# A change to a kernel

A Trainium2 kernel in raw Bass. Each change is traced through the code before it is run; then its result is given, and at the end why.

## The inputs

From the reference program:

~~~python
D_MODEL = 1024
BATCH = 1
SEQ = 512
DEPTH = 2
HEAD_DIM = 64
N_Q_HEADS = 8
N_KV_HEADS = 2
GROUP = N_Q_HEADS // N_KV_HEADS
WINDOW = 128
ATTN_BLOCK = 128
ROPE_THETA = 500000.0
ROT_DIM = HEAD_DIM // 4
ATTN_WIDTH = N_Q_HEADS * HEAD_DIM
KV_WIDTH = N_KV_HEADS * HEAD_DIM
MLSTM_HEADS = 4
MLSTM_HEAD_DIM = D_MODEL // 8
MLSTM_WIDTH = MLSTM_HEADS * MLSTM_HEAD_DIM
MLSTM_CHUNK = 128
CONV_WIDTH = D_MODEL // 2
CONV_K = 3
N_BRANCH = 3
BRANCH_WIDTH = 512
D_FF = 2816
LN_EPS = 1e-5
ALPHA = (2.0 * DEPTH) ** 0.25
BETA = (8.0 * DEPTH) ** -0.25
NEG_INF = -1e30
SIZES = (ATTN_WIDTH, KV_WIDTH, KV_WIDTH,
         MLSTM_WIDTH, MLSTM_WIDTH, MLSTM_WIDTH, MLSTM_WIDTH, MLSTM_HEADS, MLSTM_HEADS,
         CONV_WIDTH, CONV_WIDTH, CONV_WIDTH,
         N_BRANCH * D_MODEL)
P_IN = sum(SIZES)
kernel_name = "hybrid_swa_mlstm_shortconv_macaron_deepnorm"
_drawn_inputs = setup_inputs
def setup_inputs(seed: int = 0) -> dict:
    key = jax.random.key(seed)
    ks = jax.random.split(key, 16)
    nrm = jax.random.normal
    x = nrm(ks[0], (BATCH, SEQ, D_MODEL), jnp.float32)
    positions = (jnp.arange(SEQ, dtype=jnp.int32)[None, :] +
                 jax.random.randint(ks[1], (BATCH, 1), 0, 1024, dtype=jnp.int32))
    w_in = nrm(ks[2], (DEPTH, D_MODEL, P_IN), jnp.float32) * D_MODEL ** -0.5
    b_in = nrm(ks[3], (DEPTH, P_IN), jnp.float32) * 0.02
    f_off = sum(SIZES[:8])
    b_in = b_in.at[:, f_off:f_off + MLSTM_HEADS].add(jnp.linspace(3.0, 6.0, MLSTM_HEADS, dtype=jnp.float32))
    attn_sinks = nrm(ks[4], (DEPTH, N_Q_HEADS), jnp.float32) * 0.5
    mlstm_norm_w = 1.0 + 0.02 * nrm(ks[5], (DEPTH, MLSTM_WIDTH), jnp.float32)
    conv_w = nrm(ks[6], (DEPTH, CONV_K, CONV_WIDTH), jnp.float32) * CONV_K ** -0.5
    w_branch = nrm(ks[7], (DEPTH, N_BRANCH, BRANCH_WIDTH, D_MODEL), jnp.float32) * (BRANCH_WIDTH ** -0.5 * BETA)
    w_out = nrm(ks[8], (DEPTH, D_MODEL, D_MODEL), jnp.float32) * (D_MODEL ** -0.5 * BETA)
    ffn1_w_gu = nrm(ks[9], (DEPTH, D_MODEL, 2 * D_FF), jnp.float32) * D_MODEL ** -0.5
    ffn1_w_down = nrm(ks[10], (DEPTH, D_FF, D_MODEL), jnp.float32) * (D_FF ** -0.5 * BETA)
    ffn2_w_gu = nrm(ks[11], (DEPTH, D_MODEL, 2 * D_FF), jnp.float32) * D_MODEL ** -0.5
    ffn2_w_down = nrm(ks[12], (DEPTH, D_FF, D_MODEL), jnp.float32) * (D_FF ** -0.5 * BETA)
    ln_w = 1.0 + 0.02 * nrm(ks[13], (DEPTH, 3, D_MODEL), jnp.float32)
    ln_b = 0.02 * nrm(ks[14], (DEPTH, 3, D_MODEL), jnp.float32)
    return {"x": x, "positions": positions, "w_in": w_in, "b_in": b_in,
            "attn_sinks": attn_sinks, "mlstm_norm_w": mlstm_norm_w, "conv_w": conv_w,
            "w_branch": w_branch, "w_out": w_out,
            "ffn1_w_gu": ffn1_w_gu, "ffn1_w_down": ffn1_w_down,
            "ffn2_w_gu": ffn2_w_gu, "ffn2_w_down": ffn2_w_down,
            "ln_w": ln_w, "ln_b": ln_b}
def setup_inputs(seed=0):
    import zlib
    import numpy as np
    out = dict(_drawn_inputs(seed))
    spreads = {}
    factors = {'attn_sinks': 51.794, 'mlstm_norm_w': 34.887}
    for name, (base, spread) in spreads.items():
        noise = np.random.default_rng([zlib.crc32(name.encode()), seed]).standard_normal(out[name].shape)
        drawn = base * np.exp(spread * noise) if base else spread * noise
        out[name] = __import__('jax').numpy.asarray(drawn.astype(out[name].dtype))
    for name, factor in factors.items():
        out[name] = (out[name] * factor).astype(out[name].dtype)
    return out
~~~

## The kernel

This version passes the check below. Parts that the changes do not touch are left out, as marked.

~~~python
from contextlib import ExitStack
import concourse.bass as bass
import numpy as np
from concourse import mybir
F32 = mybir.dt.float32
F32R = mybir.dt.float32r
I32 = mybir.dt.int32
ALU = mybir.AluOpType
ACT = mybir.ActivationFunctionType
AX = mybir.AxisListType
P = 128
SEQ, D, DEPTH = 512, 1024, 2
KD = D // P
DFF = 2816
KF = DFF // P
NB = SEQ // P
HD = 64
NQ, NKV = 8, 2
MH = 4
ROT = HD // 4
THETA = 500000.0
WB = 512
KB = WB // P
EPS = 1e-5
ALPHA = (2.0 * DEPTH) ** 0.25
NEG = -1e30
P_IN = 7432
TWO_PI = 2.0 * np.pi
C_AQ, C_AK, C_AV, C_MQ = 0, 512, 640, 768
C_MO, C_IF, C_CX = 2304, 2816, 2824
C_GATE = C_CX + 3 * WB
B_Q, B_K, B_MQ, B_MK, B_MO, B_CX, B_CC, B_CB, B_G = 0, 4, 6, 10, 18, 22, 26, 30, 34
PAR_NW = 58
PAR_CONV = PAR_NW + 4
PAR_SINK = PAR_CONV + 12
NPAR = PAR_SINK + 8
K_ID, K_ONE, K_MASK, K_PREV, K_OWNT, K_PREVT, K_MT, K_FREQ = 0, 128, 256, 384, 512, 640, 768, 896
K_HALF_PI = 897
K_EPS = K_HALF_PI + 1
NCONST = K_EPS + 1
S_FFN = KF + 12
S_MIX = 40
S_LAYER = 2 * S_FFN + S_MIX
HALF = D // 2
N_VG = P + 8 + 256
N_ROWS = P + 8 + WB
GROUPS_FFN = ((0, 4), (4, 4), (8, 4), (12, 4), (16, 4), (20, 2)), ((0, 2), (2, 4), (6, 4), (10, 4), (14, 4), (18, 4))
GROUPS_OUT = ((0, 4), (4, 4)), ((0, 4), (4, 4))
NORMS = 3 * DEPTH
BRANCH_ORDER = (2, 0, 1)
def build(nc, xT, x_in, positions, w_in, w_branch, w_out, gu1, down1, gu2, down2, ln_w, ln_b, par_in, const_in, bias_in, out):
    ctx = ExitStack()
    with ctx:
        base = (nc.sbuf_base + 127) // 128 * 128
        top = [base]
        def at(name, shape, dt, offset):
            return nc.alloc_sbuf_tensor_at(name, shape, dt, offset=offset)
        def place(name, shape, dt=F32):
            size = int(np.prod(shape[1:])) * 4
            t = at(name, shape, dt, top[0])
            top[0] += (size + 31) // 32 * 32
            return t
        KB1 = 1024
        x_at = top[0]
        x = place("x", [P, KD, SEQ])
        xt = at("xt", [P, NB, D], F32, x_at)
        xh = place("xh", [P, KD, SEQ], F32R)
        xl = place("xl", [P, KD, SEQ], F32R)
# ... lines 69 to 74 left out
        def big(name, kb, shape, dt=F32):
            return at(name, shape, dt, big_at + int(kb * KB1))
        q = big("q", 0, [P, 4, SEQ])
        kT = big("kT", 8, [P, SEQ])
# ... lines 79 to 81 left out
        kh = big("kh", 52.25, [P, SEQ], F32R)
        vtok = big("vtok", 10, [P, NB, P])
        mq = big("mq", 12, [P, MH, SEQ])
        mk = big("mk", 20, [P, MH, SEQ])
# ... lines 86 to 92 left out
        ropetmp = big("ropetmp", 86, [P, SEQ])
        convtmp = big("convtmp", 86, [P, SEQ])
        og = big("og", 44.25, [P, 4, SEQ])
        yCl = big("yCl", 0, [P, 4, SEQ], F32R)
        yCh = big("yCh", 60.25, [P, 4, SEQ], F32R)
        yAl = big("yAl", 0, [P, 4, SEQ], F32R)
        yAh = big("yAh", 60.25, [P, 4, SEQ], F32R)
        yMh = big("yMh", 36.25, [P, 4, SEQ], F32R)
        yMl = big("yMl", 52.25, [P, 4, SEQ], F32R)
        mh = [big(f"mh{i}", (12, 20)[i], [P, 4, SEQ], F32R) for i in range(2)]
        ml = [big(f"ml{i}", (28, 60.25)[i], [P, 4, SEQ], F32R) for i in range(2)]
        CS = big("CS", 8, [P, 3, P + 1])
        ytmp = big("ytmp", 10, [P, SEQ])
        x0 = big("x0", 72, [P, KD, 256])
        sx = [at(f"sx{i}", [P, 4, P], F32, x_at + 2 * KB1 * i) for i in range(2)]
        pT = at("pT", [P, 2, SEQ], F32, x_at + 8 * KB1)
        const = place("const", [P, NCONST])
        cosT = place("cosT", [P, SEQ])
        sinT = place("sinT", [P, SEQ])
        par_all = place("par_all", [P, DEPTH, NPAR])
        kbias = place("kbias", [P, MH])
        cols = place("cols", [P, 5, 16])
        gates = place("gates", [P, 2, 16])
        gi, gf = gates[:, 0, :], gates[:, 1, :]
        gs = place("gs", [P, 16])
        mx = place("mx", [P, 4])
        nmx = place("nmx", [P, 4])
        es = place("es", [P, 4])
        sums = place("sums", [P, 4])
        dn = place("dn", [P, 12])
        dens = place("dens", [P, 4])
# ... lines 124 to 134 left out
        def tmp(name, kb, shape, dt=F32):
            assert t_at + int(kb * KB1) + int(np.prod(shape[1:])) * 4 <= nc.sbuf_usable_end
            return at(name, shape, dt, t_at + int(kb * KB1))
        lnw = tmp("lnw", 0, [P, D])
        lnb = tmp("lnb", 4, [P, D])
# ... lines 140 to 154 left out
        pm = [ctx.enter_context(nc.psum_tensor(f"main{i}", [P, SEQ], F32)) for i in range(4)]
        sd = ctx.enter_context(nc.psum_tensor("side", [P, 4, SEQ], F32))
        both_scores = sd[:, 0:2, :].rearrange("p b (j k) -> p (b j) k", j=2)
        prev_scores, own_scores = both_scores[:, :, 0:P], both_scores[:, :, P:2 * P]
        grows = nc.dram_tensor("grows", (DEPTH, 16, P), F32, kind="Internal").ap()
        spill = nc.dram_tensor("spill", (SEQ, D), F32, kind="Internal").ap()
        class Signal:
            def __init__(self, name, per_layer=0):
                self.sem = ctx.enter_context(nc.semaphore(name))
                self.name, self.per = name, per_layer
            def val(self, layer, count):
                assert layer * self.per + count > 0, self.name
                return layer * self.per + count
        class Order:
            def __init__(self, eng, own):
                self.eng, self.own = eng, own
                self.n, self.last = {}, None
            def up(self, sig=None):
                sig = sig or self.own
                self.n[sig] = self.n.get(sig, 0) + 1
                self.last = sig
                return sig.sem, 1
            def settle(self):
                self.eng.wait_ge(self.last.sem, self.n[self.last])
# ... lines 179 to 242 left out
        pT_ps = Signal("pT_ps", 8)
        pT_dve = Signal("pT_dve", 8)
        o_ps = Signal("o_ps", 8)
        o_used = Signal("o_used", 8)
        grows_out = Signal("grows_out")
        gb_in = Signal("gb_in", 16 * MH)
# ... lines 249 to 275 left out
        def f32(a):
            return a.bitcast(F32)
# ... lines 278 to 293 left out
        def loads_of(g):
            return {S_FFN: 3, S_FFN + 1: 3, S_FFN + 2: 2, S_FFN + 3: 2}.get(g % S_LAYER, 1)
# ... lines 296 to 299 left out
        def turn(v, t, b):
            return 8 * v - 4 + 2 * t + b + 1
        def half(n, h):
            k, c = slab_shape(n)
            return (0, k // 2 * c) if h == 0 else (k // 2 * c, k * c)
        def apart(eng):
            eng.sem_inc(passed.sem, 1)
        def pieces(n, h):
            a, b = half(n, h)
            if loads_of(n) != 2:
                return [(lambda t: t[:, a:b], lambda t: t[:, a:b])]
            def read(j):
                return lambda t: t[:, a:b].rearrange("p (k b j c) -> p k j b c", b=2, j=2, c=HD)[:, :, j]
            def write(j):
                return lambda t: t[:, a:b].rearrange("p (k j b c) -> p k j b c", j=2, b=2, c=HD)[:, :, j]
            return [(read(j), write(j)) for j in range(2)]
# ... lines 316 to 318 left out
            def load_rows(g, w, k0):
                slot = g % 2
                sp.wait_ge(w_lo.sem, 2 * g - 2)
                for h in range(2):
                    dst = raw[slot][:, 2 * N_VG * h:2 * N_VG * h + 2 * N_VG].rearrange("p (k c) -> p k c", c=N_VG)
                    at_ = 0
                    for c, n in ((C_AV, P), (C_IF, 8), (C_MQ + 1024, 256)):
                        sp.dma_start(dst[:, :, at_:at_ + n],
                                     w[:, k0 + 2 * h:k0 + 2 * h + 2, c:c + n]).then_inc(raw_in[slot][h].sem, 16)
                        at_ += n
# ... lines 329 to 342 left out
            def tiles(w, layer):
                return w[layer].rearrange("(k p) n -> p k n", p=P)
            def gate_up(g, gu, layer, j, i):
                load(g, tiles(gu, layer)[:, :, i * 256 + j * DFF:i * 256 + j * DFF + 256])
            def rows(layer, j):
                for dst, src in ((lnw, ln_w), (lnb, ln_b)):
                    sp.dma_start(dst[:, :], src[layer, j].partition_broadcast(P)).then_inc(rows_in_.sem, 16)
            def token_tile(src, t):
                return src[P * t:P * t + P, :]
# ... lines 352 to 447 left out
        def _(act):
            o = Order(act, own_act)
            def split_half(g, h):
                slot = g % 2
                if h == 0 and g >= 2:
                    act.wait_ge(slab_done.sem, g - 1)
                act.wait_ge(raw_in[slot][h].sem, arrived[g])
                for get, put in pieces(g, h):
                    ins = act.activation(put(wh[slot]), get(raw[slot]), ACT.Copy)
                ins.then_inc(*o.up(w_hi))
            def split(g):
                for h in range(2):
                    split_half(g, h)
            def high(v, t):
                for b in range(2):
                    act.wait_ge(turned.sem, turn(v, t, b))
                    act.activation(xh[:, 4 * b:4 * b + 4, P * t:P * t + P],
                                   sd[:, 2 * (t % 2) + b, :].rearrange("p (c t) -> p c t", c=4),
                                   ACT.Copy).then_inc(*o.up(xhi_ready))
            def start():
                for i in range(4):
                    some, c = slice(512 * i, 512 * i + 512), slice(2 * i, 2 * i + 2)
                    act.wait_ge(w0_in[i].sem, 16)
                    act.activation(wh[0][:, some], raw[0][:, some], ACT.Copy).then_inc(*o.up(w_hi if i % 2 else begin_hi))
                    act.wait_ge(x0_in[i].sem, 16)
                    act.activation(xh[:, c, 0:256], x0[:, c, :], ACT.Copy).then_inc(*o.up(xhi_ready))
                act.wait_ge(w1_in.sem, 16)
                act.activation(wh[1][:, 0:512], raw[1][:, 0:512], ACT.Copy).then_inc(*o.up(begin_hi))
                act.wait_ge(raw_in[1][0].sem, 16)
                act.activation(wh[1][:, 512:1024], raw[1][:, 512:1024], ACT.Copy).then_inc(*o.up(w_hi))
                split_half(1, 1)
                high(0, 2)
                high(0, 3)
            def root(L, t):
                act.wait_ge(var_ready.sem, NB * L + t + 1)
                act.activation(lsd[:, t:t + 1], lag[:, t, 1:2], ACT.Sqrt,
                               bias=const[:, K_EPS:K_EPS + 1]).then_inc(*o.up(root_ready))
# ... lines 485 to 499 left out
            def ffn(layer, f):
                n0 = layer * S_LAYER + f * (S_FFN + S_MIX)
                for i in range(KF // 2):
# ... lines 503 to 508 left out
                    for m in range(2):
                        act.wait_ge(hid_f.sem, hid_f.val(layer, 22 * f + 2 * i + m + 1))
                        act.activation(hh[:, 2 * i + m, :], hp[m][:, :], ACT.Copy).then_inc(*o.up(hid_h))
                    split(n0 + 2 * i + 3)
                if f == 0:
                    act.wait_ge(kb_ready.sem, kb_ready.val(layer, 1))
                for j in range(1, 10):
                    split(n0 + KF + j + 1)
                    if layer == 0 and f == 0 and j == 6:
                        act.wait_ge(angles_ready.sem, 1)
                        act.activation(turns[:, :], angle[:, :], ACT.Abs).then_inc(*o.up())
# ... lines 520 to 558 left out
                    act.wait_ge(decay_row.sem, decay_row.val(layer, 1))
                    act.activation(mrow[0:1, 80:96], mrow[0:1, 64:80], ACT.Exp).then_inc(*o.up())
                    act.wait_ge(g_rows.sem, g_rows.val(layer, 1))
                    act.activation(rf[:, :], rg[:, :], ACT.Exp, bias=rz[:, 0:1], scale=-1.0).then_inc(*o.up())
                    act.activation(ri[:, :], rm[:, :], ACT.Exp, scale=-1.0).then_inc(*o.up())
                    act.activation(rb[:, :], ra[:, :], ACT.Exp, bias=rz[:, 1:2]).then_inc(*o.up(exp_rows))
            def attn_exp(layer, u):
                b = sx[u % 2]
                act.wait_ge(sc_max.sem, sc_max.val(layer, u + 1))
                for j in range(4):
                    act.activation(b[:, j, :], own_scores[:, j, :], ACT.Exp, bias=nmx[:, j:j + 1], scale=float(HD) ** -0.5,
                                   accum_out=sums[:, j:j + 1])
                act.activation(es[:, :], es[:, :], ACT.Exp).then_inc(*o.up(sc_exp))
            def attn_out(layer, u):
                blk, jj = divmod(u, 2)
                act.wait_ge(o_ps.sem, o_ps.val(layer, u + 1))
                act.activation(yA[:, :, P * blk:P * blk + P].rearrange("p (g j) t -> p g j t", g=2)[:, :, jj],
                               sd[:, 3, 0:256].rearrange("p (a t) -> p a t", a=2), ACT.Copy).then_inc(*o.up(o_used))
            def mem1(layer, h):
                act.wait_ge(dm_ready.sem, dm_ready.val(layer, h + 1))
                for n in range(NB):
                    c = 4 * n + h
                    ins = act.activation(Dm[:, n, :], Dm[:, n, :], ACT.Exp, bias=cols[:, 0, c:c + 1])
                ins.then_inc(*o.up(dexp))
            def mem2(layer, h):
                act.wait_ge(m2_ps.sem, m2_ps.val(layer, h + 1))
                act.activation(numh[:, 0:3, :], sd[:, 1, 0:3 * P + 3].rearrange("p (n t) -> p n t", n=3)[:, :, 0:P], ACT.Copy)
                act.activation(numh[:, 3, :], sd[:, 3, 0:P], ACT.Copy).then_inc(*o.up(numl_ready))
            def mem3(layer, h):
                act.wait_ge(mvar.sem, mvar.val(layer, h + 1))
                act.activation(rst[:, :], rst[:, :], ACT.Sqrt).then_inc(*o.up(mstd))
            def mem4(layer, h):
                act.wait_ge(ym_ready.sem, ym_ready.val(layer, h + 1))
                act.activation(yMh[:, h, :], ytmp[:, :], ACT.Copy).then_inc(*o.up(ym_hi))
            def mixer(layer):
                n1 = layer * S_LAYER + S_FFN
                for s in range(S_MIX - 2):
                    if s:
                        split(n1 + s + 1)
                    if 8 <= s < 16:
                        attn_out(layer, s - 8)
                    if s >= 18 and s < 30:
                        h, r = divmod(s - 18, 3)
                        if r == 1:
                            mem3(layer, h)
                        if r == 2:
                            mem4(layer, h)
                    if 17 <= s < 27 and (s - 17) % 3 == 0:
                        mem1(layer, (s - 17) // 3)
                    if s == 2:
                        memory_gates(layer, s)
                    if s < 18:
                        if s >= 2 and s != 5:
                            evacuate(layer, s)
                    elif s < 36:
# ... lines 614 to 622 left out
                        elif t >= 4:
                            for m in range(4):
                                k = 4 * (t - 4) + m
                                act.wait_ge(merged.sem, merged.val(layer, k + 1))
                                act.activation(mh[k // 4][:, k % 4, :], x[:, k, :], ACT.Copy).then_inc(*o.up(mg_hi))
                    if s == 5:
                        for i in range(4):
                            act.wait_ge(roped.sem, roped.val(layer, i + 1))
                            act.activation(qh[:, i, :], q[:, i, :], ACT.Copy).then_inc(*o.up(qk_hi))
                        memory_gates(layer, s)
                        act.wait_ge(roped.sem, roped.val(layer, 5))
                        act.activation(kh[:, :], kT[:, :], ACT.Copy).then_inc(*o.up(qk_hi))
                    if 6 <= s < 14:
                        attn_exp(layer, s - 6)
                    if s in (15, 16):
                        for c in (2 * (s - 15), 2 * (s - 15) + 1):
                            act.wait_ge(yc_f.sem, yc_f.val(layer, c + 1))
                            act.activation(yCh[:, c, :], convtmp[:, :], ACT.Copy).then_inc(*o.up(yc_hi))
                    if s == 23:
                        act.wait_ge(slab_done.sem, n1 + s + 1)
                        for c in range(4):
                            act.activation(yAh[:, c, :], yA[:, c, :], ACT.Copy).then_inc(*o.up(ya_hi))
                    if s >= 18 and s < 30 and (s - 18) % 3 == 0:
                        mem2(layer, (s - 18) // 3)
                act.activation(lut[:, :], ident[:, 0:1], ACT.Sqrt)
# ... lines 648 to 654 left out
        def _(pool):
            o = Order(pool, own_pool)
            G = nc.gpsimd
            def angles():
                an, tu, part = angle[:, :], turns[:, :], cosT[:, :]
                def then(ins, sig=None):
                    ins.then_inc(*o.up(sig))
                    o.settle()
                    apart(pool)
# ... lines 664 to 678 left out
        def _(dve):
            o = Order(dve, own_dve)
            V = nc.vector
            def split_half(g, h):
                slot = g % 2
                dve.wait_ge(w_hi.sem, 2 * g + h + 1)
                for get, put in pieces(g, h):
                    ins = V.tensor_tensor(put(wl[slot]), get(raw[slot]), f32(put(wh[slot])), ALU.subtract)
                ins.then_inc(*o.up(w_lo))
            def split(g):
                for h in range(2):
                    split_half(g, h)
            def low(v, t):
                for b in range(2):
                    dve.wait_ge(xhi_ready.sem, 8 * v + 2 * t + b + 1)
                    some = (slice(None), slice(4 * b, 4 * b + 4), slice(P * t, P * t + P))
                    V.tensor_tensor(xl[some], sd[:, 2 * (t % 2) + b, :].rearrange("p (c t) -> p c t", c=4), f32(xh[some]),
                                    ALU.subtract).then_inc(*o.up(x_ready))
# ... lines 697 to 713 left out
            def part_of(L, p, t, done, ps):
                if t < NB - 1:
                    dve.wait_ge(part_done.sem, 6 * L + 3 * p + t + 1)
                else:
                    dve.wait_ge(slab_done.sem, done)
                some = xt[:, t, HALF * p:HALF * p + HALF]
                V.scalar_tensor_tensor(out=some, in0=some, scalar=ALPHA, in1=ps, op0=ALU.mult,
                                       op1=ALU.add).then_inc(*o.up(acc_free if p and t == NB - 1 else None))
                o.settle()
                V.bn_stats(lst[:, t, p, :], some).then_inc(*o.up())
            def first_part(L, t, done):
                if L % 3 == 1:
                    dve.wait_ge(x_back[t].sem, 16 * (L // 3 + 1))
                elif L == 0:
                    dve.wait_ge(xt_in[t].sem, 16)
                part_of(L, 0, t, done, sd[:, t, :])
            def stats(L, t, done):
                part_of(L, 1, t, done, pm[t][:, :])
                o.settle()
                apart(dve)
                V.bn_aggr(lag[:, t, :], lst[:, t, :, :]).then_inc(*o.up(var_ready))
            def scale(L, t):
                o.settle()
                V.scalar_tensor_tensor(out=xt[:, t, :], in0=xt[:, t, :], scalar=lag[:, t, 0:1], in1=lnw[:, :],
                                       op0=ALU.subtract, op1=ALU.mult).then_inc(*o.up())
            def finish(L, t):
                dve.wait_ge(root_ready.sem, NB * L + t + 1)
                V.reciprocal(lri[:, t:t + 1], lsd[:, t:t + 1]).then_inc(*o.up())
                o.settle()
                last = L == NORMS - 1 and t == NB - 1
                for c in (slice(0, HALF), slice(HALF, D)) if last else (slice(0, D),):
                    V.scalar_tensor_tensor(out=xt[:, t, c], in0=xt[:, t, c], scalar=lri[:, t:t + 1], in1=lnb[:, c],
                                           op0=ALU.mult, op1=ALU.add).then_inc(*o.up(z_ready))
# ... lines 747 to 772 left out
            def ffn(layer, f):
                n0 = layer * S_LAYER + f * (S_FFN + S_MIX)
                L = 3 * layer + 2 * f
# ... lines 776 to 798 left out
            def rope(layer, s, t):
                dve.wait_ge(proj.sem, proj.val(layer, proj_count(s)))
                V.stream_shuffle(ropetmp[:, :], t, swap).then_inc(*o.up())
                o.settle()
                V.tensor_tensor(ropetmp[:, :], ropetmp[:, :], sinT[:, :], ALU.mult).then_inc(*o.up())
                V.tensor_tensor(t, t, cosT[:, :], ALU.mult).then_inc(*o.up())
                o.settle()
                V.tensor_tensor(t, t, ropetmp[:, :], ALU.add).then_inc(*o.up(roped))
                o.settle()
            def heads(a):
                return a.rearrange("p (h c) -> p h c", h=2)
            def rows_out(layer, i):
# ... lines 811 to 822 left out
                if first:
                    V.tensor_tensor(gates[:, :, 4 * t:4 * t + 4], ps[:, P:P + 8].rearrange("p (g h) -> p g h", g=2),
                                    brow[:, P:P + 8].rearrange("p (g h) -> p g h", g=2), ALU.add).then_inc(
                                        *o.up(gate_in if t == NB - 1 else None))
                    V.tensor_tensor(vtok[:, t, :], ps[:, 0:P], brow[:, 0:P], ALU.add)
                    V.tensor_tensor(mvt[:, t, 0:2, 0:P], heads(ps[:, P + 8:N_VG]), heads(brow[:, P + 8:N_VG]), ALU.add).then_inc(*o.up(rows_used))
                else:
# ... lines 830 to 871 left out
            def four(a):
                return a.unsqueeze(1).broadcast_to([P, 4, P])
            def attn_scores(layer, u):
                jj = u % 2
                dve.wait_ge(sc_ps.sem, sc_ps.val(layer, u + 1))
                if u < 2:
# ... lines 878 to 882 left out
                o.settle()
                sink = par_all[:, layer, PAR_SINK:PAR_SINK + 8].rearrange("p (g j) -> p g j", g=2)[:, :, 2 * jj:2 * jj + 2]
                top = mx[:, :].rearrange("p (g a) -> p g a", g=2)
                V.scalar_tensor_tensor(out=top, in0=top, scalar=float(HD) ** -0.5, in1=sink, op0=ALU.mult,
                                       op1=ALU.max).then_inc(*o.up())
                o.settle()
                V.tensor_tensor(es[:, :].rearrange("p (g a) -> p g a", g=2), sink, top, ALU.subtract)
                V.tensor_scalar(nmx[:, :], mx[:, :], -1.0, None, ALU.mult).then_inc(*o.up(sc_max))
            def attn_norm(layer, u):
                b = sx[u % 2]
                dve.wait_ge(sc_exp.sem, sc_exp.val(layer, u + 1))
                V.tensor_tensor(sums[:, :], sums[:, :], es[:, :], ALU.add).then_inc(*o.up())
                o.settle()
                V.reciprocal(mx[:, :], sums[:, :]).then_inc(*o.up())
                o.settle()
                V.tensor_tensor(b[:, :, :], b[:, :, :], mx[:, :].unsqueeze(2).broadcast_to([P, 4, P]),
                                ALU.mult).then_inc(*o.up(p_ready))
            def attn_pT(layer, u):
                def turned_p(w):
                    return pT[:, w, :].rearrange("p (j t) -> p j t", j=4)
                dve.wait_ge(pT_ps.sem, pT_ps.val(layer, u + 1))
                if u < 2:
                    V.tensor_copy(pT[:, 1, :], sd[:, 2, :]).then_inc(*o.up(pT_dve))
                else:
                    V.tensor_tensor(turned_p(0), n4(sd[:, 2, :]), four(prev_turned), ALU.mult)
                    V.tensor_tensor(turned_p(1), n4(sd[:, 2, :]), four(own_turned), ALU.mult).then_inc(*o.up(pT_dve))
            def of_head(kind, h):
                return cols[:, kind, :].rearrange("p (n h) -> p n h", h=4)[:, :, h]
            def n4(a):
                return a.rearrange("p (n t) -> p n t", n=NB)
            def n3(a):
                return a[:, 0:3 * P + 3].rearrange("p (n t) -> p n t", n=3)
            def mem1(layer, h):
                dve.wait_ge(gb_in.sem, gb_in.val(layer, 16 * h + 16))
                mt = const[:, K_MT:K_MT + P].unsqueeze(1).broadcast_to([P, NB, P])
                V.scalar_tensor_tensor(out=Dm[:, :, :], in0=gb[:, :, :], scalar=-1.0, in1=mt,
                                       op0=ALU.mult, op1=ALU.add).then_inc(*o.up(dm_ready))
                dve.wait_ge(m1_ps.sem, m1_ps.val(layer, h + 1))
                V.tensor_tensor(kw[:, :, :], n4(sd[:, 2, :]), of_head(3, h).unsqueeze(2).broadcast_to([P, NB, P]),
                                ALU.mult).then_inc(*o.up())
                dve.wait_ge(dexp.sem, dexp.val(layer, h + 1))
                V.tensor_tensor(Dm[:, :, :], Dm[:, :, :], n4(sd[:, 0, :]), ALU.mult).then_inc(*o.up(s_ready))
            def mem2(layer, h):
                dve.wait_ge(m2_ps.sem, m2_ps.val(layer, h + 1))
                V.tensor_copy(CS[:, 0, :], sd[:, 2, 0:P + 1]).then_inc(*o.up())
                for n in (1, 2):
                    o.settle()
                    V.scalar_tensor_tensor(out=CS[:, n, :], in0=CS[:, n - 1, :], scalar=cols[:, 4, 4 * n + h:4 * n + h + 1],
                                           in1=sd[:, 2, (P + 1) * n:(P + 1) * n + P + 1], op0=ALU.mult,
                                           op1=ALU.add).then_inc(*o.up(st_ready if n == 2 else None))
# ... lines 933 to 973 left out
            def mem4(layer, h):
                dve.wait_ge(m4_ps.sem, m4_ps.val(layer, h + 1))
                V.scalar_tensor_tensor(out=ytmp[:, :], in0=sd[:, 1, :], scalar=par_all[:, layer, PAR_NW + h:PAR_NW + h + 1],
                                       in1=og[:, h, :], op0=ALU.mult, op1=ALU.mult).then_inc(*o.up(ym_ready))
                dve.wait_ge(ym_hi.sem, ym_hi.val(layer, h + 1))
                V.tensor_tensor(yMl[:, h, :], ytmp[:, :], f32(yMh[:, h, :]), ALU.subtract).then_inc(*o.up(ym_lo))
# ... lines 980 to 1011 left out
            def projected(layer, s):
                dve.wait_ge(proj.sem, proj.val(layer, proj_count(s)))
            def mixer(layer):
                n1 = layer * S_LAYER + S_FFN
                L = 3 * layer + 1
# ... lines 1017 to 1083 left out
        def _(pe):
            T = nc.tensor
            def weights(g):
                kk, cw = slab_shape(g)
                return (w[g % 2][:, 0:kk * cw].rearrange("p (k c) -> p k c", c=cw) for w in (wh, wl))
            def weights_ready(g, k):
                half_of = half(g, 1)[0] // slab_shape(g)[1]
                if k in (0, half_of):
                    pe.wait_ge(w_lo.sem, 2 * g + (2 if k else 1))
            def slab(g, banks, rh, rl, before_m=None, middle=None, between=None):
                kk, cw = slab_shape(g)
                W, L_ = weights(g)
                ms = range(len(banks))
                order = [(k, m) for m in ms for k in range(kk)] if between else [(k, m) for k in range(kk) for m in ms]
                for k, m in order:
# ... lines 1099 to 1108 left out
                    ins = T.matmul(out, hi, rl(k), start=False, stop=k == kk - 1)
                    if between and k == kk - 1 and m < len(banks) - 1:
                        ins.then_inc(between.sem, 1)
                ins.then_inc(slab_done.sem, 1)
            def xhk(k):
                return xh[:, k, :]
            def xlk(k):
                return xl[:, k, :]
            def turn_tile(v, t):
                if v:
                    pe.wait_ge(z_ready.sem, NB * (v - 1) + t + 1)
                    if t >= 2:
                        pe.wait_ge(x_ready.sem, 8 * v + 2 * (t - 2) + 2)
                else:
                    pe.wait_ge(xt_in[t].sem, 16)
                for b in range(2):
                    for c in range(4):
                        ins = T.transpose(sd[:, 2 * (t % 2) + b, P * c:P * c + P], xt[:, t, P * (4 * b + c):P * (4 * b + c) + P],
                                          ident)
                    ins.then_inc(turned.sem, 1)
            def first_rows(layer, v, g):
                def tile_of(t, s):
                    if s == 0:
                        pe.wait_ge(x_ready.sem, 8 * v + 2 * t + 2)
                    ins = rows_slab(g + s, pm[t][:, 0:N_VG], t, xhk, xlk, 4 * s, s == 0, s == 1)
                    if t == NB - 1:
                        ins.then_inc(slab_done.sem, 1)
                    elif s == 1:
                        ins.then_inc(rows_at.sem, 1)
# ... lines 1138 to 1145 left out
            def second_rows(layer, g, middle):
                for t in range(NB):
                    if t == 1:
                        pe.wait_ge(proj.sem, proj.val(layer, proj_count(4)))
                    if t == 2:
                        middle()
                    ins = rows_slab(g, pm[(1, 0, 2, 3)[t]][:, 0:256], t, xhk, xlk, 0, True, True)
                    if t < NB - 1:
                        ins.then_inc(rows_at.sem, 1)
                ins.then_inc(slab_done.sem, 1)
            def first_pair(v, g):
                for part in range(2):
# ... lines 1158 to 1160 left out
                    for s in range(2):
                        W, L_ = weights(g + s)
                        if part == 0 and s == 1 and v:
                            pe.wait_ge(acc_free.sem, v)
                        for k in range(KD):
                            if part == 0:
# ... lines 1167 to 1171 left out
                                elif k % 2 == 0:
                                    pe.wait_ge((w_lo if k % 4 else begin_lo).sem, k // 4 + 1)
                                    pe.wait_ge(x_ready.sem, k // 2 + 1)
                                if v and k == 4:
                                    turn_tile(v, 2 + s)
                                elif s and not v and k in (4, 6):
                                    if k == 4:
                                        pe.wait_ge(const_in_.sem, 16)
# ... lines 1180 to 1188 left out
            def rows_slab(g, ps, t, rh, rl, k0, first, last, ready=None):
                kk = slab_shape(g)[0]
                W, L_ = weights(g)
                tile = slice(P * t, P * t + P)
                for k in range(kk):
# ... lines 1194 to 1197 left out
                    a, b = rh(k0 + k)[:, tile], rl(k0 + k)[:, tile]
                    T.matmul(ps, a, W[:, k, :], start=first and k == 0, stop=False)
                    T.matmul(ps, a, L_[:, k, :], start=False, stop=False)
                    ins = T.matmul(ps, b, W[:, k, :], start=False, stop=last and k == kk - 1)
                return ins
            def to_tokens(L, g, groups, rh, rl, ready):
                for i, (k0, _) in enumerate(groups[0]):
                    end = i == len(groups[0]) - 1
                    for t in range(NB):
                        ins = rows_slab(g, sd[:, t, :], t, rh, rl, k0, i == 0, end, ready)
                        if end and t < NB - 1:
                            ins.then_inc(part_done.sem, 1)
                    ins.then_inc(slab_done.sem, 1)
# ... lines 1211 to 1217 left out
                for t in range(NB):
                    ins = rows_slab(g, pm[t][:, :], t, rh, rl, ka, len(groups[1]) == 2, False)
                    if t == NB - 1:
                        ins.then_inc(slab_done.sem, 1)
                    if t == 2 and L < NORMS - 1:
                        turn_tile(L + 1, 0)
                    ins = rows_slab(g + 1, pm[t][:, :], t, rh, rl, kb, False, True)
                    ins.then_inc(part_done.sem if t < NB - 1 else slab_done.sem, 1)
                    if t == 2 and L < NORMS - 1:
                        turn_tile(L + 1, 1)
            def ffn(layer, f):
                n0 = layer * S_LAYER + f * (S_FFN + S_MIX)
                first_pair(3 * layer + 2 * f, n0)
                for i in range(1, KF // 2):
                    pe.wait_ge(silu_ready.sem, silu_ready.val(layer, 22 * f + 2 * i))
                    slab(n0 + 2 * i, (0, 1), xhk, xlk)
                    pe.wait_ge(hid_f.sem, hid_f.val(layer, 22 * f + 2 * i))
                    slab(n0 + 2 * i + 1, (2, 3), xhk, xlk)
                to_tokens(3 * layer + 2 * f, n0 + KF, GROUPS_FFN, lambda k: hh[:, k, :], lambda k: hl[:, k, :],
                          lambda k: pe.wait_ge(hid_l.sem, hid_l.val(layer, 22 * f + k + 1)))
            def middle_job(layer, s):
# ... lines 1239 to 1247 left out
                if s == 5:
                    pe.wait_ge(carry.sem, carry.val(layer, 1))
                    apart(pe)
                    T.transpose(sd[0:16, 2, 300:301], mrow[0:1, 32:48], ident[0:1, 0:1])
                    T.transpose(sd[0:16, 2, 301:302], mrow[0:1, 48:64], ident[0:1, 0:1]).then_inc(carry_ps.sem, 1)
                if s == 6:
                    pe.wait_ge(exp_rows.sem, exp_rows.val(layer, 1))
                    apart(pe)
                    for i, row in enumerate((ra, rf, ri, rb)):
                        T.transpose(sd[:, 3, 16 * i:16 * i + 16], row[:, :], ident[0:16, 0:16])
                    T.matmul(sd[:, 3, 64:80], ones[0:1, :], mrow[0:1, 80:96], start=True, stop=True).then_inc(cols_ps.sem, 1)
                if 7 <= s < 15:
                    u = s - 7
                    b = sx[u % 2]
                    pe.wait_ge(p_ready.sem, p_ready.val(layer, u + 1))
                    if u == 0:
                        pe.wait_ge(cols_ready.sem, cols_ready.val(layer, 1))
                    for j in range(4):
                        ins = T.transpose(sd[:, 2, P * j:P * j + P], b[:, j, :], ident)
                    ins.then_inc(pT_ps.sem, 1)
                if 18 <= s < 30:
                    h, r = divmod(s - 18, 3)
                    if r == 0:
                        pe.wait_ge(s_ready.sem, s_ready.val(layer, h + 1))
                        if h:
                            pe.wait_ge(ym_ready.sem, ym_ready.val(layer, h))
                        for n in range(NB):
                            out_ = sd[:, 1, (P + 1) * n:(P + 1) * n + P + 1] if n < 3 else sd[:, 3, 0:P + 1]
                            T.matmul(out_, Dm[:, n, :], mvt[:, n, h, :], start=True, stop=True)
                        for n in range(NB - 1):
                            ins = T.matmul(sd[:, 2, (P + 1) * n:(P + 1) * n + P + 1], kw[:, n, :], mvt[:, n, h, :], start=True, stop=True)
# ... lines 1279 to 1285 left out
                    if r == 2:
# ... lines 1287 to 1289 left out
                        ins.then_inc(m4_ps.sem, 1)
                if 17 <= s < 27 and (s - 17) % 3 == 0:
                    h = (s - 17) // 3
                    if h == 0:
                        pe.wait_ge(o_used.sem, o_used.val(layer, 8))
                        pe.wait_ge(pT_dve.sem, pT_dve.val(layer, 8))
                        pe.wait_ge(proj.sem, proj.val(layer, proj_count(9)))
                        pe.wait_ge(rows_used.sem, rows_used.val(layer, 2 * NB))
                    for n in range(NB):
                        c = slice(P * n, P * n + P)
                        T.matmul(sd[:, 0, c], mk[:, h, c], mq[:, h, c], start=True, stop=True)
                    for n in range(NB):
                        c = slice(P * n, P * n + P)
                        ins = T.transpose(sd[:, 2, c], mk[:, h, c], ident)
                    ins.then_inc(m1_ps.sem, 1)
            def end_job(layer, s):
                if 7 <= s < 15:
                    u = s - 7
                    blk = u // 2
                    pe.wait_ge(pT_dve.sem, pT_dve.val(layer, u + 1))
                    if u:
                        pe.wait_ge(o_used.sem, o_used.val(layer, u))
                    ws = (0, 1) if u >= 2 else (1,)
                    for g in range(2):
                        for w in ws:
                            for a in range(2):
                                ins = T.matmul(sd[HD * a:HD * a + HD, 3, P * g:P * g + P],
                                               vtok[:, blk - 1 + w, HD * g:HD * g + HD],
                                               pT[:, w, P * (2 * g + a):P * (2 * g + a) + P], start=w == ws[0], stop=w == 1)
                    ins.then_inc(o_ps.sem, 1)
                if 6 <= s < 14:
                    u = s - 6
                    blk, jj = divmod(u, 2)
                    if u == 0:
                        pe.wait_ge(qk_lo.sem, qk_lo.val(layer, 5))
                    else:
                        pe.wait_ge(sc_exp.sem, sc_exp.val(layer, u))
                    k0 = 1 if u < 2 else 0
                    keys = slice(P * (blk - 1 + k0), P * (blk + 1))
                    for a in range(2):
                        for i, (b, c) in enumerate(((qh, kh), (qh, kl), (ql, kh))):
                            for g in range(2):
                                half_ = slice(HD * g, HD * g + HD)
                                ins = T.matmul(sd[:, g, 256 * a + P * k0:256 * a + 256],
                                               b[half_, 2 * jj + a, P * blk:P * blk + P], c[half_, keys],
                                               start=i == 0, stop=i == 2)
                    ins.then_inc(sc_ps.sem, 1)
            def mixer(layer):
                n1 = layer * S_LAYER + S_FFN
                first_rows(layer, 3 * layer + 1, n1)
                for s in range(2, 36):
# ... lines 1341 to 1345 left out
                    elif s in (6, 7):
                        pe.wait_ge(rows_used.sem, rows_used.val(layer, NB + 2 * s - 10))
                    elif s < 18 and s != 5:
                        pe.wait_ge(proj.sem, proj.val(layer, proj_count(s - 2)))
                    if s == 4:
# ... lines 1351 to 1364 left out
                        def before(m):
                            if m == 2:
                                middle_job(layer, s)
                            pe.wait_ge(sig_ready.sem, sig_ready.val(layer, 4 * t + m + 1))
# ... lines 1369 to 1377 left out
def proj_count(s):
    return 2 * (s - 1) if s < 4 else 5 if s < 6 else 5 + 2 * (s - 5)
def params(b_in, attn_sinks, mlstm_norm_w, conv_w):
    out = np.zeros((DEPTH, P, NPAR), np.float32)
    for la in range(DEPTH):
        b = b_in[la]
        bq = b[C_AQ:C_AQ + 512].reshape(2, 4, HD)
        for j in range(4):
            out[la, :, B_Q + j] = np.concatenate([bq[0, j], bq[1, j]])
# ... lines 1387 to 1394 left out
def bias_rows(b_in):
    return np.ascontiguousarray(np.concatenate(
        [b_in[:, C_AV:C_AV + P], b_in[:, C_IF:C_IF + 8], b_in[:, C_MQ + 1024:C_MQ + 1536]], axis=1), np.float32)
def constants():
# ... lines 1399 to 1404 left out
    half = ROT // 2
    for h in (0, HD):
        for d in range(half):
            c[h + d + half, K_FREQ] = THETA ** (-2.0 * d / ROT)
# ... lines 1409 to 1415 left out
def kernel(x, positions, w_in, b_in, attn_sinks, mlstm_norm_w, conv_w, w_branch, w_out,
# ... lines 1417 to 1431 left out
    args = [nc.dram_tensor(n, v.shape, mybir.dt.from_np(v.dtype), kind="ExternalInput").ap() for n, v in arrays.items()]
    out = nc.dram_tensor("out", (SEQ, D), F32, kind="ExternalOutput").ap()
# ... lines 1434 to 1437 left out
~~~

## The check

Each version is built for the chip and then run in the instruction-level simulator with its race detector on. The run must end, and the outputs must be finite and agree with the reference within bounds. A version can fail by a data race, a semaphore race, a deadlock, NaN or inf, wrong values, a read of memory that it has not written, or a refusal by the build. The simulator fills memory that was never written with NaN and refuses most reads of bytes that still belong to an earlier tile. The race detector takes semaphore waits and drains, with what follows from them, as order. Queue order serves between TensorE's matmuls and transposes, except in the row-tile case below; on another engine it does not order a compute instruction's write after an earlier compute instruction's read, whatever the distance. It also counts as data races, when nothing orders them, two engines on one PSUM bank and 32-partition quadrant, reads included; two matmuls from different row tiles of one tiling mode into one bank and quadrant; and two Pool instructions in which different Q7 cores both read or both write the same 16 partitions, the cores being counted from each operand's start partition. A wait on an engine's compute instruction covers its earlier compute instructions. Most reads of SBUF or PSUM bytes last written under another tensor's name are refused, padding included.

## Change 1, to the kernel above

~~~diff
--- before.py
+++ after.py
@@ -105,7 +105,7 @@
         ytmp = big("ytmp", 10, [P, SEQ])
         x0 = big("x0", 72, [P, KD, 256])
         sx = [at(f"sx{i}", [P, 4, P], F32, x_at + 2 * KB1 * i) for i in range(2)]
-        pT = at("pT", [P, 2, SEQ], F32, x_at + 8 * KB1)
+        pT = at("pT", [P, 2, 2, SEQ], F32, x_at + 8 * KB1)
         const = place("const", [P, NCONST])
         cosT = place("cosT", [P, SEQ])
         sinT = place("sinT", [P, SEQ])
@@ -573,7 +573,7 @@
                 blk, jj = divmod(u, 2)
                 act.wait_ge(o_ps.sem, o_ps.val(layer, u + 1))
                 act.activation(yA[:, :, P * blk:P * blk + P].rearrange("p (g j) t -> p g j t", g=2)[:, :, jj],
-                               sd[:, 3, 0:256].rearrange("p (a t) -> p a t", a=2), ACT.Copy).then_inc(*o.up(o_used))
+                               sd[:, 3, 256 * jj:256 * jj + 256].rearrange("p (a t) -> p a t", a=2), ACT.Copy).then_inc(*o.up(o_used))
             def mem1(layer, h):
                 act.wait_ge(dm_ready.sem, dm_ready.val(layer, h + 1))
                 for n in range(NB):
@@ -595,7 +595,8 @@
                 for s in range(S_MIX - 2):
                     if s:
                         split(n1 + s + 1)
-                    if 8 <= s < 16:
+                    if 9 <= s < 17 and s % 2:
+                        attn_out(layer, s - 9)
                         attn_out(layer, s - 8)
                     if s >= 18 and s < 30:
                         h, r = divmod(s - 18, 3)
@@ -899,10 +900,10 @@
                                 ALU.mult).then_inc(*o.up(p_ready))
             def attn_pT(layer, u):
                 def turned_p(w):
-                    return pT[:, w, :].rearrange("p (j t) -> p j t", j=4)
+                    return pT[:, u % 2, w, :].rearrange("p (j t) -> p j t", j=4)
                 dve.wait_ge(pT_ps.sem, pT_ps.val(layer, u + 1))
                 if u < 2:
-                    V.tensor_copy(pT[:, 1, :], sd[:, 2, :]).then_inc(*o.up(pT_dve))
+                    V.tensor_copy(pT[:, u % 2, 1, :], sd[:, 2, :]).then_inc(*o.up(pT_dve))
                 else:
                     V.tensor_tensor(turned_p(0), n4(sd[:, 2, :]), four(prev_turned), ALU.mult)
                     V.tensor_tensor(turned_p(1), n4(sd[:, 2, :]), four(own_turned), ALU.mult).then_inc(*o.up(pT_dve))
@@ -1260,6 +1261,8 @@
                     u = s - 7
                     b = sx[u % 2]
                     pe.wait_ge(p_ready.sem, p_ready.val(layer, u + 1))
+                    if u:
+                        pe.wait_ge(pT_dve.sem, pT_dve.val(layer, u))
                     if u == 0:
                         pe.wait_ge(cols_ready.sem, cols_ready.val(layer, 1))
                     for j in range(4):
@@ -1303,20 +1306,20 @@
                         ins = T.transpose(sd[:, 2, c], mk[:, h, c], ident)
                     ins.then_inc(m1_ps.sem, 1)
             def end_job(layer, s):
-                if 7 <= s < 15:
-                    u = s - 7
-                    blk = u // 2
-                    pe.wait_ge(pT_dve.sem, pT_dve.val(layer, u + 1))
-                    if u:
-                        pe.wait_ge(o_used.sem, o_used.val(layer, u))
-                    ws = (0, 1) if u >= 2 else (1,)
-                    for g in range(2):
-                        for w in ws:
-                            for a in range(2):
-                                ins = T.matmul(sd[HD * a:HD * a + HD, 3, P * g:P * g + P],
-                                               vtok[:, blk - 1 + w, HD * g:HD * g + HD],
-                                               pT[:, w, P * (2 * g + a):P * (2 * g + a) + P], start=w == ws[0], stop=w == 1)
-                    ins.then_inc(o_ps.sem, 1)
+                if 7 <= s < 15 and s % 2 == 0:
+                    blk = (s - 8) // 2
+                    if blk:
+                        pe.wait_ge(o_used.sem, o_used.val(layer, 2 * blk))
+                    ws = (0, 1) if blk else (1,)
+                    for jj in range(2):
+                        pe.wait_ge(pT_dve.sem, pT_dve.val(layer, 2 * blk + jj + 1))
+                        for g in range(2):
+                            for w in ws:
+                                for a in range(2):
+                                    ins = T.matmul(sd[HD * a:HD * a + HD, 3, 256 * jj + P * g:256 * jj + P * g + P],
+                                                   vtok[:, blk - 1 + w, HD * g:HD * g + HD],
+                                                   pT[:, jj, w, P * (2 * g + a):P * (2 * g + a) + P], start=w == ws[0], stop=w == 1)
+                        ins.then_inc(o_ps.sem, 1)
                 if 6 <= s < 14:
                     u = s - 6
                     blk, jj = divmod(u, 2)
~~~

### Trace

1. The hunks, in order.
- `pT` becomes `[P, 2, 2, SEQ]`, at `x_at + 8 * KB1`.
- ScalarE `attn_out` reads `sd[:, 3, 256*jj : 256*jj+256]`; waits `o_ps`, increments `o_used`.
- ScalarE `mixer` calls `attn_out(s-9)` and `attn_out(s-8)` at s = 9, 11, 13, 15.
- VectorE `turned_p` and the `tensor_copy` write `pT[:, u % 2, w, :]`.
- TensorE `middle_job` gains `wait_ge(pT_dve, u)` before the transposes into `sd[:, 2]`.
- TensorE `end_job` runs at s = 8, 10, 12, 14, two groups `jj` each, into `sd[:, 3, 256*jj + P*g ...]`; waits `o_used >= 2*blk` and `pT_dve >= 2*blk+jj+1`; increments `o_ps` after each `jj`.

2. Space of `pT`. The new size is 2·2·512·4 = 8192 bytes per partition, offsets 8 KiB to 16 KiB of `x_at`. `x` is 8·512·4 = 16384 bytes, so `pT` ends exactly at the end of `x` and stops short of `xh`. `sx[0]` and `sx[1]` hold offsets 0 to 4 KiB. The new bytes, 12 to 16 KiB, are `xt[:, 3, :]` and `x[:, 6:8, :]`. TensorE's `turn_tile` read of tile 3 comes before the transposes in the same queue, and `attn_pT` waits `pT_ps` on those transposes, so that read is covered. The spill of `xt` to DRAM and VectorE's `mixer` are left out; whether a wait covers tile 3 cannot be shown from the printed lines.

3. First reads of `pT`. For blk = 0, `ws = (1,)`, so TensorE reads `pT[:, 0, 1]` and `pT[:, 1, 1]`, written by `tensor_copy` at u = 0 and u = 1. For blk = 1, u = 2 and 3 write both w of slots 0 and 1. Each read follows `pT_dve >= 2*blk+jj+1`, which is u+1. Every byte read has been written under the name `pT`.

4. Rewrite of a `pT` slot. u = 2 writes slot 0 after `pT_ps >= 3`, raised in `middle_job` at s = 9. The last reader of slot 0, u = 0, is `end_job` at s = 8, earlier on TensorE, and a wait on an engine's compute instruction covers its earlier compute instructions. u = 3 (s = 10, middle) follows the same s = 8 job. u = 7 (s = 14, middle) follows blk 2 at s = 12. The slots are safe.

5. Bank 2. The old `end_job` wait `pT_dve >= u+1` kept the next transposes behind VectorE's read of `sd[:, 2, :]`; at odd s it is gone. The new line `pe.wait_ge(pT_dve.sem, pT_dve.val(layer, u))` puts transposes u after read u−1, for u = 1 to 7. `pT_dve` comes from `attn_pT(u-1)`, which needs only `pT_ps >= u`, raised one step earlier, and the old job already waited for that value before this point. This wait adds no cycle. At s = 17, h = 0 still waits `pT_dve >= 8`.

6. Counts. `o_ps` gets 4 blocks × 2 = 8 per layer and `o_used` gets u = 0,1 | 2,3 | 4,5 | 6,7 = 8, both matching `per_layer` 8. `pT_dve.val` is asked for 1,2 at s = 8 and 7,8 at s = 14. `attn_pT(1)` needs the middle job of s = 8, which comes before that step's end job.

7. Deadlock through the later `attn_out`? ScalarE at s = 9 runs `split(n1+10)`, which waits `slab_done >= n1+9`, the slab of s = 8, and then waits `o_ps >= 1` and `>= 2`, from the end job of s = 8. That job needs `pT_dve >= 2`, back through `p_ready` to `attn_exp(1)` at ScalarE's s = 7, already issued. TensorE at s = 10 waits `o_used >= 2`, raised at ScalarE's s = 9. The last pair, s = 15, gives `o_used = 8` for s = 17. No cycle shows in the printed lines.

8. Bank 3, geometry. `sd` is `[P, 4, SEQ]` fp32, so `sd[:, 3, :]` is 512·4 = 2048 bytes, one bank. jj = 0 writes columns 0 to 255, jj = 1 columns 256 to 511. a = 0 writes partitions 0 to 63, a = 1 partitions 64 to 127, so each jj touches all four quadrants. `attn_out` reads all 128 partitions.

9. Bank 3, accumulation. Per quadrant pair the order is g = 0: w = 0 (start), w = 1 (stop), then g = 1, then the next jj. Each group ends before the next `start` on its quadrants. The Trainium skill, "PSUM — Partial Sum Buffer", states that `first_mm` clears bits and not data, so jj = 0's finished values survive jj = 1's start. All these matmuls contract over 128 partitions from partition 0, a single row tile. Values are unaffected.

10. Bank 3, write after read across blocks. blk = 1 writes after `o_used >= 2`, which covers both reads of blk 0; blk = 3 waits 6. For blk = 0 the earlier use is `sd[:, 3, 0:80]` at s = 6, and the middle job at s = 7 waits `cols_ready`. The earlier readers of columns 256 to 511, `high` and `low` of tile 3, are behind `pe.wait_ge(x_ready.sem, 8 * v + 2 * t + 2)` in `first_rows`. These are ordered.

11. Bank 3, within a block. Can ScalarE read while TensorE writes? At s = 8 TensorE issues jj = 0's four matmuls, the last with `then_inc(o_ps.sem, 1)`, giving 1. It then waits `pT_dve >= 2` and issues jj = 1's four matmuls into columns 256 to 511. ScalarE's `attn_out(0)` waits `o_ps >= 1` only and reads columns 0 to 255.
- Does an earlier ScalarE wait cover jj = 1? The one TensorE wait before it at s = 9 is `slab_done >= n1+9`. The end job of s = 8 follows that slab: it also holds the score matmuls of u = 2, whose exponentials ScalarE issues last in its s = 8, and it needs VectorE results from that slab's middle job. `attn_exp(2)` at ScalarE's s = 8 waits `sc_max >= 3`.
- VectorE's `attn_scores(2)` raises `sc_max` after `dve.wait_ge(sc_ps.sem, ...(u + 1))` = 3. `sc_ps = 3` is raised by the score matmuls in `end_job` at s = 8, u = 2, in the second `if`, after the jj = 1 matmuls.
- So jj = 1 precedes `sc_ps = 3`, then `sc_max = 3`, then ScalarE's wait in `attn_exp(2)` at s = 8, then `attn_out(0)` at s = 9. The chain orders the read after the write.

12. The same chain for the other blocks. s = 10: scores u = 4, `attn_exp(4)` at ScalarE's s = 10, then `attn_out(2)` at s = 11. s = 12: u = 6, likewise. s = 14: the condition `6 <= s < 14` is false, so no score matmuls follow and `attn_exp` does not run at s = 14. The last is `attn_exp(7)` at s = 13, covering the end job of s = 13 only. At s = 15 ScalarE runs `split(n1+16)`: `slab_done >= n1+15`, the slab of s = 14, whose increment sits on the slab's last matmul, ahead of the end job. `raw_in` depends through SyncE on `w_lo >= 2g-2`, the split of slab n1+15, which reaches only `slab_done >= n1+14`. `evacuate(14)` waits on a projection no later than that slab. Then `attn_out(6)` waits `o_ps >= 7`, which is jj = 0 of blk 3, and reads columns 0 to 255 of bank 3. Nothing printed orders it with jj = 1's eight matmuls into columns 256 to 511, on the same quadrants. The same skill page states that two engines on one bank and quadrant collide even on disjoint columns, and the check counts this as a data race.

13. Weighing. Steps 3 to 11 close. Step 2 leaves the spill of tile 3 unseen, and the call site of `end_job` and the body of `evacuate` are left out. The printed lines leave `attn_out(6)` in layer 0 unordered with blk 3's jj = 1 matmuls in PSUM bank 3, on every schedule. The forecast is a data race at that point.

Verdict before the run: it fails with a data race (chance of passing: 17 in 100).

### Result

The version failed with a data race.

~~~text
PsumBankConflict: PSUM bank conflict (core 0): Activation READ(side) and the earlier PE WRITE(side) both use PSUM bank 7, partitions 0-31, and nothing orders them: the earlier instruction is PE instruction #2666 and engine Activation is only synchronized with PE instructions through #2659.
Prior Instruction I-9130 :  PE Matmult out=[dt.float32@side_set+1920:[[2048, 64], [1, 128]]] in=[dt.float32@pT_95_set+1792:[[2048, 128], [1, 128]], dt.float32@vtok_67_set+448:[[512, 128], [1, 64]]] start_tensor_calc=False stop_tensor_calc=True tile_size=(128, 64) tile_position=(0, 0) 
Current Instruction I-1425 : ACT Activation wait:S[o_ps]>=7 out=[dt.float32@yA_75_set+384:[[2048, 128], [1024, 2], [1, 128]]] in=[dt.float32@side_set+1536:[[2048, 128], [1, 256]], 0, 1, 0] func=ActivationFunctionType.Copy  update:S[o_used]++1
~~~

## Trying a fix

Step 12 found this. The prior PE #2666 is a jj = 1 matmul, columns 384 to 511 of bank 7; the Activation READ is `attn_out(6)` behind `o_ps>=7`, covered only through PE #2659. The read must await its block's second increment, 8 here.

~~~diff
--- before.py
+++ after.py
@@ -572,5 +572,5 @@
             def attn_out(layer, u):
                 blk, jj = divmod(u, 2)
-                act.wait_ge(o_ps.sem, o_ps.val(layer, u + 1))
+                act.wait_ge(o_ps.sem, o_ps.val(layer, 2 * blk + 2))
                 act.activation(yA[:, :, P * blk:P * blk + P].rearrange("p (g j) t -> p g j t", g=2)[:, :, jj],
                                sd[:, 3, 256 * jj:256 * jj + 256].rearrange("p (a t) -> p a t", a=2), ACT.Copy).then_inc(*o.up(o_used))
~~~

Both reads of a block now wait for counts 2, 4, 6 or 8, so each follows all of its block's matmuls. The total stays 8 per layer. The job of s = 14 needs `o_used` 6, from ScalarE's s = 13, and `pT_dve` 8, which rests on `attn_exp(7)` of s = 13, so no cycle shows. What remains is the doubled `pT` over tile 3, whose spill and reload waits are left out. Chance of passing: 87 in 100.

The patched version passed the check.

The run confirms the cure in the simulator; the patched version was not run on a chip. The wait adds no more order than the fault needs: in blocks 0 to 2 the score chain already gave it. It gives up only the overlap of `attn_out(6)` with the second group of block 3. No printed wait now uses the odd counts of `o_ps`. That tile 3's spill and reload are covered rests on left-out lines.

## Why change 1 failed

The rule comes from the Trainium skill, "PSUM — Partial Sum Buffer": two engines must not access one bank and quadrant at once, even on disjoint columns. By that page an overlap on a chip raises `PSUM_COLLISION` and corrupts reads (not run). Before the change the wait for `u + 1` was enough: the matmuls of one `u` were written per `o_ps` increment, and those of the next waited for `o_used >= u + 1`, the release by this reader.

The trace in hindsight. The forecast was right. Step 12 decided it, naming `attn_out(6)`, `o_ps >= 7` and jj = 1's eight matmuls.

One detail in step 12 is false: "`w_lo >= 2g-2`, the split of slab n1+15, which reaches only `slab_done >= n1+14`". With g = n1+16, 2g−2 = 2(n1+14)+2, so it is the split of slab n1+14, which waits `slab_done >= n1+13`. The finding stands. That wait is printed in `load_rows`; `load` is left out.

Steps 11 and 12 rested on left-out lines for `end_job`'s call site and `evacuate`; the synchronization that the message reports shows that neither covers the reported jj = 1 matmul of block 3. The patched version keeps the larger `pT`, so step 2's doubt about tile 3 raised nothing in the simulator.

To carry over. When a change packs two results into one PSUM bank and signals after each, check that the reader of the first is ordered against every later matmul into that bank and quadrant: either the reader waits for the matmul, or the matmul waits for the reader. Where early trips are ordered only through another loop's semaphores, run the last trip, where that loop may have ended.
